# A change to a kernel

A Trainium2 kernel in Tile. Each change is traced through the code before it is run; then its result is given, and at the end why.

## The inputs

From the reference program:

~~~python
D_MODEL = 1024
BATCH = 1
SEQ = 1024
DEPTH = 2
N_MIXERS = 2
N_MLSTM_LAYERS = (DEPTH + 1) // 2
N_CONV_LAYERS = DEPTH // 2
MLSTM_INNER = 2 * D_MODEL
MLSTM_HEADS = 4
MLSTM_HEAD_DIM = MLSTM_INNER // MLSTM_HEADS
QKV_BLOCK = 4
MLSTM_CONV = 4
CHUNK = 64
CONF_KERNEL = 31
D_FF = 2816
FFN_CONV = 3
EPS = 1e-6
kernel_name = "hybrid_mlstm_conformer_convffn_adaln"
_first_inputs = setup_inputs
_narrow_inputs = setup_inputs
~~~

The reference program's inputs, by name, type and shape:

~~~text
x: float32 [1, 1024, 1024]
c: float32 [1, 1024]
ada_w: float32 [2, 1024, 6144]
ada_b: float32 [2, 6144]
norm_mix_g: float32 [2, 1024]
norm_ffn_g: float32 [2, 1024]
final_g: float32 [1024]
mlstm_w_up: float32 [1, 1024, 4096]
mlstm_conv_w: float32 [1, 4, 2048]
mlstm_conv_b: float32 [1, 2048]
mlstm_wq: float32 [1, 512, 4, 4]
mlstm_wk: float32 [1, 512, 4, 4]
mlstm_wv: float32 [1, 512, 4, 4]
mlstm_w_if: float32 [1, 6144, 8]
mlstm_b_if: float32 [1, 8]
mlstm_ln_w: float32 [1, 2048]
mlstm_skip: float32 [1, 2048]
mlstm_w_down: float32 [1, 2048, 1024]
conf_w_pw1: float32 [1, 1024, 2048]
conf_b_pw1: float32 [1, 2048]
conf_dw_w: float32 [1, 31, 1024]
conf_dw_b: float32 [1, 1024]
conf_ln_g: float32 [1, 1024]
conf_ln_b: float32 [1, 1024]
conf_w_pw2: float32 [1, 1024, 1024]
conf_b_pw2: float32 [1, 1024]
ffn_w_up: float32 [2, 1024, 5632]
ffn_conv_w: float32 [2, 3, 5632]
ffn_conv_b: float32 [2, 5632]
ffn_w_down: float32 [2, 2816, 1024]
~~~

## The kernel

This version passes the check below. Parts that the changes do not touch are left out, as marked.

~~~python
from contextlib import ExitStack
import concourse.bass as bass
import concourse.tile as tile
from concourse import mybir
from concourse._compat import with_exitstack
F32 = mybir.dt.float32
F32R = mybir.dt.float32r
AF = mybir.ActivationFunctionType
ALU = mybir.AluOpType
PSUM = bass.MemoryType.PSUM
DRAM = bass.MemoryType.DRAM
P = 128
D = 1024
S = 1024
DEPTH = 2
KB = D // P
HS = 512
NHALF = S // HS
INNER = 2048
IB = INNER // P
HEADS = 4
CB = IB // HEADS
DH = INNER // HEADS
NJ = S // P
FF = 2816
FB = FF // P
MK = 4
CK = 31
FK = 3
# ... lines 30 to 60 left out
for _name, _w in (("ident", P), ("posmask", P), ("mask4", 32), ("sel16", 8)):
    CON[_name] = (_n, _w)
    _n += _w
NCON = _n
NWX = 64 + 3 * 128
@with_exitstack
def trunk(ctx, tc, a):
    nc = tc.nc
    v, sc, gp, pe = nc.vector, nc.scalar, nc.gpsimd, nc.tensor
    dma = nc.sync.dma_start
    main = ctx.enter_context(tc.tile_pool(name="main", bufs=1))
    hpool = ctx.enter_context(tc.tile_pool(name="hpool", bufs=8))
    wpool = ctx.enter_context(tc.tile_pool(name="wpool", bufs=3))
# ... lines 74 to 79 stand in the diff
        return f"{s}_{uid[0]}"
    def ps(shape=(P, HS)):
        return psum.tile(list(shape), F32, tag="ps", name=nm("ps"), padded_shape=[P, HS])
    def t512(dt=F32, tag="t512"):
        return tpool.tile([P, HS], dt, tag=tag, name=nm(tag))
    par = main.tile([P, NPAR], F32, name="par")
    dma(par, a["par"])
    con = main.tile([P, NCON], F32, name="con")
    dma(con, a["con"])
    def pv(name, *idx):
        o, w = PAR[name]
        i = 0
        dims = {
            "ada_b": (DEPTH, 48),
            "gmix": (DEPTH, KB),
            "gffn": (DEPTH, KB),
            "mcw": (MK, IB),
            "fcw": (DEPTH, FK, 2 * FB),
            "fcb": (DEPTH, 2 * FB),
            "dww": (CK, KB),
        }.get(name, (w,))
        for n, k in zip(dims, idx):
            i = i * n + k
        left = 1
        for n in dims[len(idx):]:
            left *= n
            i *= n
        return par[:, o + i : o + i + left]
    def cv(name):
        o, w = CON[name]
        return con[:, o : o + w]
    ones = main.tile([P, P], F32, name="ones")
    gp.memset(ones, 1.0)
# ... lines 113 to 127 stand in the diff
    def scale_of(layer, which, k0, k1):
        g = pv("gmix" if which == 0 else "gffn", layer)
        b = 24 * which + 8
        v.scalar_tensor_tensor(
            sclA[:, layer, which, k0:k1], mod[:, layer, b + k0 : b + k1], 1.0, g[:, k0:k1], ALU.add, ALU.mult
        )
    def ada_part(layer, part):
        for k in range(KB):
            ada_block(layer, 8 * part + k)
        if part in (1, 4):
            scale_of(layer, part // 3, 0, KB)
# ... lines 139 to 184 stand in the diff
                A = sclA[:, layer, which, k : k + 1]
                sh = mod[:, layer, 24 * which + k : 24 * which + k + 1]
                t = t512()
                v.scalar_tensor_tensor(t, x[:, k, c0 : c0 + HS], A, r, ALU.mult, ALU.mult)
                hi = acts[k][:, 0, c0 : c0 + HS]
                sc.activation(hi, t, AF.Identity, bias=sh)
                v.scalar_tensor_tensor(
# ... lines 192 to 212 stand in the diff
        if halves_first:
            order = [(m, h) for h in range(NHALF) for m in range(KB)]
        for m, h in order:
            o = ps()
            n, last = 0, 3 * len(ws) - 1
            for w, pr in zip(ws, ins):
                for i, j in PASS:
                    pe.matmul(o, w[:, i, m * P : (m + 1) * P], pr[h][:, j, :], start=n == 0, stop=n == last)
# ... lines 221 to 259 stand in the diff
            m4 = keep.tile([P, 2, IB, 4], F32, name="m4")
# ... lines 261 to 267 stand in the diff
            for g in gst:
# ... lines 269 to 275 stand in the diff
                wif = [
                    wxt[:, IB * 16 + n * IB * 32 : IB * 16 + (n + 1) * IB * 32].rearrange(
                        "p (j g o) -> p j g o", j=IB, g=8
                    )
                    for n in range(3)
                ]
                wq = pv("wq").rearrange("p (j o) -> p j o", j=IB)
                wv = pv("wv").rearrange("p (j o) -> p j o", j=IB)
                def fold(out, wsmall, wide, n):
                    b = wsmall.rearrange("p j (u o) -> p j u o", u=1).broadcast_to([P, IB, n, 4])
                    v.tensor_tensor(wide, wide, b, ALU.mult)
                    v.tensor_reduce(out, wide, mybir.AxisListType.X, ALU.add)
                wk4 = mp.tile([P, IB, 4], F32, name="wk4", bufs=1)
                dma(wk4, a["wk"])
                g1 = mp.tile([P, IB, 8], F32, name="g1", bufs=1)
                g1k = mp.tile([P, IB, 8], F32, name="g1k", bufs=1)
                mm = mp.tile([P, IB, 4], F32, name="mm", bufs=1)
                fold(g1, wq, wif[0], 8)
                fold(g1k, wk4, wif[1], 8)
                v.tensor_tensor(g1, g1, g1k, ALU.add)
                fold(g2[:, :, 0:8], wv, wif[2], 8)
                v.tensor_reduce(g2[:, :, 8:9].rearrange("p j u -> p (j u)"), wv, mybir.AxisListType.X, ALU.add)
                fold(mm, wq, wkx, 4)
                v.tensor_scalar(mm, mm, float(DH) ** -0.5, None, ALU.mult)
                m4r = mp.tile([P, 2, IB, 4], F32R, name="m4r", bufs=1)
# ... lines 301 to 320 stand in the diff
                    for h in range(NHALF):
                        sl = slice(h * HS, (h + 1) * HS)
                        og = ps()
                        pe.matmul(og, gs, xr[h][:, 0], start=True, stop=False)
                        pe.matmul(og, gs, xr[h][:, 1], start=False, stop=True)
                        if j == 0:
                            v.tensor_copy(grow[:, sl], og[:16, :])
                        else:
                            v.tensor_tensor(grow[:, sl], og[:16, :], grow[:, sl], ALU.add)
                    bv = mp.tile([P, 137], F32, tag="bv", name=nm("bv"))
                    gp.tensor_tensor(
                        bv[:, 0:128].rearrange("p (n o) -> p n o", o=4),
                        wv[:, j : j + 1, :].broadcast_to([P, 32, 4]),
                        mask4.rearrange("p (n u) -> p n u", u=1).broadcast_to([P, 32, 4]),
                        ALU.mult,
                    )
                    gp.tensor_copy(bv[:, 128:137], g2[:, j, :])
                    vt = mp.tile([P, NJ, P], F32, tag="vt", name=nm("vt"))
                    hd, jj = divmod(j, CB)
                    for J0 in range(0, NJ, 3):
                        n = min(3, NJ - J0)
                        ov = ps()
                        for q in range(n):
                            t0 = MK - 1 + (J0 + q) * P
                            pe.matmul(
                                ov[:, q * 137 : (q + 1) * 137], u[:, t0 : t0 + P], bv, start=True, stop=True
                            )
                        o3 = ov[:, : n * 137].rearrange("p (q c) -> p q c", c=137)
                        sc.copy(vt[:, J0 : J0 + n, :], o3[:, :, 0:128])
                        gt = gtok[:, J0 : J0 + n, :]
                        if j == 0:
                            v.tensor_copy(gt, o3[:, :, 128:136])
                        else:
                            v.tensor_tensor(gt, gt, o3[:, :, 128:136], ALU.add)
                        vm = vmean[:, hd, J0 : J0 + n]
                        o1 = o3[:, :, 136:137].rearrange("p q u -> p (q u)")
                        if jj == 0:
                            v.tensor_copy(vm, o1)
# ... lines 359 to 367 stand in the diff
                for J in range(NJ):
                    pe.matmul(
                        og[:, J * 8 : (J + 1) * 8],
                        grow[:, J * P : (J + 1) * P],
                        cv("sel16")[:16],
                        start=True,
                        stop=True,
                    )
                v.tensor_tensor(gtok, gtok, og[:, : NJ * 8].rearrange("p (j g) -> p j g", g=8), ALU.add)
                gord = mp.tile([P, 8, NJ], F32, name="gord", bufs=1)
                v.tensor_tensor(
                    gord,
                    gtok.rearrange("p j g -> p g j"),
                    pv("bif").rearrange("p (g u) -> p g u", u=1).broadcast_to([P, 8, NJ]),
                    ALU.add,
                )
                R = HEADS * NJ
# ... lines 385 to 435 left out
                for d in range(1, NJ):
# ... lines 437 to 439 left out
                    src = kt[:, :, d - 1 : d - 1 + step * (n - 1) + 1 : step]
                    v.tensor_tensor(dst, src, row[:, 0, :, d - 1 : NJ - 1], ALU.add)
                ok = ps()
                pe.matmul(
                    ok[:, : HEADS * NJ * NJ],
                    ones[:1, :],
                    kt.rearrange("p h n -> p (h n)"),
                    start=True,
                    stop=True,
                )
                at = mp.tile([P, R], F32, name="gat", bufs=1)
                oa = ps()
                pe.transpose(oa[:, :R], A, ident[:R, :R])
                v.tensor_copy(at, oa[:, :R])
                v.tensor_tensor(
                    biases.rearrange("p h i j -> p (h i) j"),
                    ok[:, : HEADS * NJ * NJ].rearrange("p (r j) -> p r j", j=NJ),
# ... lines 457 to 520 stand in the diff
                cv("posmask").rearrange("p (u t) -> p u t", u=1).broadcast_to([P, nJ, P]),
                ALU.add,
            )
            qs = []
            for cc in range(CB):
# ... lines 526 to 633 stand in the diff
                    sg = t512()
                    sc.activation(sg, og, AF.Sigmoid, bias=pv("bpw1", KB + j))
                    us = u[:, CK - 1 + h * HS : CK - 1 + (h + 1) * HS]
                    v.scalar_tensor_tensor(us, oa, pv("bpw1", j), sg, ALU.add, ALU.mult)
                y = ys[j]
                sc.activation(y, u[:, CK - 1 :], AF.Identity, scale=pv("dww", CK - 1, j), bias=pv("dwb", j))
                for i in range(CK - 1):
                    v.scalar_tensor_tensor(y, u[:, i : i + S], pv("dww", i, j), y, ALU.mult, ALU.add)
            v.tensor_tensor(gb2, mod[:, L, 16:24], pv("bpw2"), ALU.mult)
            s8 = [hpool.tile([P, 2, S], F32R, tag="h", name=nm("cs")) for _ in range(KB)]
            for h in range(NHALF):
                sl = slice(h * HS, (h + 1) * HS)
                acc = t512()
                v.tensor_tensor(acc, ys[0][:, sl], ys[1][:, sl], ALU.add)
                for j in range(2, KB):
                    v.tensor_tensor(acc, acc, ys[j][:, sl], ALU.add)
                om = ps()
# ... lines 651 to 653 left out
                sq = t512()
                for j in range(KB):
                    v.tensor_tensor(ys[j][:, sl], ys[j][:, sl], mu, ALU.subtract)
                    if j == 0:
                        sc.activation(sq, ys[j][:, sl], AF.Square)
                    else:
                        s = t512()
                        sc.activation(s, ys[j][:, sl], AF.Square)
                        v.tensor_tensor(sq, sq, s, ALU.add)
                ov = ps()
                pe.matmul(ov, ones, sq, start=True, stop=True)
                r = t512()
                sc.activation(r, ov, AF.Sqrt, scale=1.0 / D, bias=epst)
                v.reciprocal(r, r)
                for j in range(KB):
                    y = ys[j][:, sl]
                    v.scalar_tensor_tensor(y, y, pv("clng")[:, j : j + 1], r, ALU.mult, ALU.mult)
# ... lines 671 to 705 stand in the diff
                o, x[:, k, c0 : c0 + HS], pv("gfin")[:, k : k + 1], r, ALU.mult, ALU.mult
            )
            dma(a["out"][:, k, c0 : c0 + HS], o)
def layout(inp):
    import numpy as np
    f = {k: np.asarray(t) for k, t in inp.items()}
    def col(t):
        t = t.reshape(-1, t.shape[-1])
        return t.reshape(t.shape[0], -1, P).transpose(2, 0, 1).reshape(P, -1)
    def blocks(w):
        k, m = w.shape
        return w.reshape(k // P, P, m // P, P).transpose(2, 1, 0, 3).reshape(m // P, P, k)
    def small(w):
        return w.reshape(IB, P, 4).transpose(1, 0, 2).reshape(P, IB * 4)
# ... lines 720 to 746 left out
    o = CON["mask4"][0]
# ... lines 748 to 751 left out
    wkx = np.broadcast_to(wk.reshape(IB, 32, 1, 16), (IB, 32, 4, 16)).reshape(IB, P, 16)
    wide = [wkx.transpose(1, 0, 2).reshape(P, -1)]
    wif = f["mlstm_w_if"][0].reshape(3, IB, 32, 4, 8).transpose(0, 1, 2, 4, 3)
    wif = np.broadcast_to(wif[:, :, :, None], (3, IB, 32, 4, 8, 4)).reshape(3, IB, P, 32)
    wide += [w.transpose(1, 0, 2).reshape(P, -1) for w in wif]
    arrays = {
        "x": f["x"][0].T.reshape(KB, P, S).transpose(1, 0, 2),
        "crep": np.broadcast_to(f["c"], (P, D)),
        "par": par,
        "con": con,
        "wk": small(wk).reshape(P, IB, 4),
# ... lines 763 to 772 stand in the diff
        "fdown": f["ffn_w_down"].reshape(DEPTH, FB, P, D),
    }
    return {k: np.ascontiguousarray(t) for k, t in arrays.items()}
def kernel(**inputs):
    import numpy as np
    import concourse.bacc as bacc
    from concourse.bass_utils import run_bass_kernel_spmd
    arrays = layout(inputs)
    nc = bacc.Bacc("TRN2", target_bir_lowering=False, num_devices=1)
    aps = {
        k: nc.dram_tensor(f"in_{k}", t.shape, mybir.dt.from_np(t.dtype), kind="ExternalInput").ap()
        for k, t in arrays.items()
    }
    aps["out"] = nc.dram_tensor("out_y", (P, KB, S), F32, kind="ExternalOutput").ap()
    with tile.TileContext(nc) as tc:
        trunk(tc, aps)
    r = run_bass_kernel_spmd(nc, [{f"in_{k}": t for k, t in arrays.items()}], core_ids=[0])
    y = r.results[0]["out_y"]
    return np.ascontiguousarray(y.transpose(1, 0, 2).reshape(D, S).T)[None]
~~~

## The check

Each version is built for the chip and then run in the instruction-level simulator with its race detector on. The run must end, and the outputs must be finite and agree with the reference within bounds. A version can fail by a data race, a semaphore race, a deadlock, NaN or inf, wrong values, a read of memory that it has not written, or a refusal by the build. The simulator fills memory that was never written with NaN and refuses most reads of bytes that still belong to an earlier tile. Tile gives a tile its slot at its first write; tiles of one tag take their slots in the order in which the code first writes them, while other ready work may be reordered; a deadlock over slots is found when the kernel is built.

## Change 1, to the kernel above

~~~diff
--- before.py
+++ after.py
@@ -74,6 +74,8 @@
     tpool = ctx.enter_context(tc.tile_pool(name="tpool", bufs=4))
     psum = ctx.enter_context(tc.tile_pool(name="psum", bufs=8, space=PSUM))
     dpool = ctx.enter_context(tc.tile_pool(name="dpool", bufs=1, space=DRAM))
+    def phase(name, bufs=1):
+        return tc.tile_pool(name=name, bufs=bufs, reuse_waits="tile")
     uid = [0]
     def nm(s):
         uid[0] += 1
@@ -113,15 +115,15 @@
     epst = main.tile([P, 1], F32, name="epst")
     gp.memset(epst, EPS)
     ident = cv("ident")
-    x = main.tile([P, KB, S], F32, name="x")
+    x_ = []
     mod = main.tile([P, DEPTH, 48], F32, name="mod")
     sclA = main.tile([P, DEPTH, 2, KB], F32, name="sclA")
-    crep_ = []
+    ada_ = []
     def raw_tile():
         return wpool.tile([P, 1024], F32, tag="raw", name=nm("raw"))
     def ada_block(layer, b):
-        crep = crep_[0]
-        w = raw_tile()
+        crep, pool = ada_
+        w = pool.tile([P, D], F32, tag="ada", name=nm("ada"), bufs=3)
         dma(w, a["ada"][layer, b])
         v.scalar_tensor_tensor(w, w, 1.0, crep, ALU.mult, ALU.mult, accum_out=mod[:, layer, b : b + 1])
         v.tensor_tensor(mod[:, layer, b : b + 1], mod[:, layer, b : b + 1], pv("ada_b", layer, b), ALU.add)
@@ -139,46 +141,58 @@
     def split(raw, out_hi, out_lo):
         sc.copy(out_hi, raw)
         v.tensor_tensor(out_lo, raw, out_hi.bitcast(F32), ALU.subtract)
-    def load_weight(src, tag, pool, bufs=3):
+    def load_weight(src, tag="wu", pool=wpool, bufs=3):
         r = raw_tile()
         dma(r, src)
         w = pool.tile([P, 2, 1024], F32R, tag=tag, name=nm(tag), bufs=bufs)
         split(r, w[:, 0], w[:, 1])
         return w
+    def load_weight_part(src, n):
+        r = raw_tile()
+        dma(r[:, : n * P], src)
+        w = wpool.tile([P, 2, 1024], F32R, tag="wu", name=nm("wu"))
+        split(r[:, : n * P], w[:, 0, : n * P], w[:, 1, : n * P])
+        return w
     PASS = ((0, 0), (0, 1), (1, 0))
-    def proj(w, acts, c0):
+    def proj_k(o, w, acts, c0, k, nk):
+        for n, (i, j) in enumerate(PASS):
+            pe.matmul(
+                o,
+                w[:, i, k * P : (k + 1) * P],
+                acts[k][:, j, c0 : c0 + HS],
+                start=k == 0 and n == 0,
+                stop=k == nk - 1 and n == 2,
+            )
+    def proj(w, acts, c0, nk=KB):
         o = ps()
-        n = 0
-        for k in range(KB):
-            for i, j in PASS:
-                pe.matmul(
-                    o,
-                    w[:, i, k * P : (k + 1) * P],
-                    acts[k][:, j, c0 : c0 + HS],
-                    start=n == 0,
-                    stop=n == 3 * KB - 1,
-                )
-                n += 1
+        for k in range(nk):
+            proj_k(o, w, acts, c0, k, nk)
         return o
-    def rms_scale(h):
+    def rms_scale(x, h, on_pe=False):
         c0 = h * HS
-        acc = t512()
-        sc.activation(acc, x[:, 0, c0 : c0 + HS], AF.Square)
-        for k in range(1, KB):
-            s = t512()
-            sc.activation(s, x[:, k, c0 : c0 + HS], AF.Square)
-            v.tensor_tensor(acc, acc, s, ALU.add)
         o = ps()
-        pe.matmul(o, ones, acc, start=True, stop=True)
+        if on_pe:
+            for k in range(KB):
+                s = t512()
+                sc.activation(s, x[:, k, c0 : c0 + HS], AF.Square)
+                pe.matmul(o, ones, s, start=k == 0, stop=k == KB - 1)
+        else:
+            acc = t512()
+            sc.activation(acc, x[:, 0, c0 : c0 + HS], AF.Square)
+            for k in range(1, KB):
+                s = t512()
+                sc.activation(s, x[:, k, c0 : c0 + HS], AF.Square)
+                v.tensor_tensor(acc, acc, s, ALU.add)
+            pe.matmul(o, ones, acc, start=True, stop=True)
         r = t512()
         sc.activation(r, o, AF.Sqrt, scale=1.0 / D, bias=epst)
         v.reciprocal(r, r)
         return r
-    def norm(layer, which, first=None):
+    def norm(x, layer, which, first=None):
         acts = [hpool.tile([P, 2, S], F32R, tag="h", name=nm("h")) for _ in range(KB)]
         for h in range(NHALF):
             c0 = h * HS
-            r = rms_scale(h)
+            r = rms_scale(x, h, on_pe=first is not None)
             for k in range(KB):
                 if first is not None and h == 0:
                     first(k)
@@ -192,21 +206,39 @@
                     acts[k][:, 1, c0 : c0 + HS], t, sh, hi.bitcast(F32), ALU.add, ALU.subtract
                 )
         return acts
-    def causal_conv(pool, o_halves, taps, bias, nk, out_tag):
-        u = pool.tile([P, nk - 1 + S], F32, tag="u", name=nm("u"))
+    def up_stream(srcs, acts, lead=3):
+        ws = {}
+        def load(i):
+            if i < len(srcs) and i not in ws:
+                ws[i] = load_weight(srcs[i])
+        for i in range(lead):
+            load(i)
+        for h in range(NHALF):
+            os = [ps() for _ in range(lead)]
+            for k in range(KB):
+                for i in range(lead):
+                    proj_k(os[i], ws[i], acts, h * HS, k, KB)
+            for i in range(lead):
+                yield i, h, os[i]
+        for i in range(lead, len(srcs)):
+            load(i)
+            load(i + 1)
+            for h in range(NHALF):
+                yield i, h, proj(ws[i], acts, h * HS)
+    def conv_tile(pool, nk):
+        u = pool.tile([P, nk - 1 + S], F32, tag="u", name=nm("u"), bufs=3)
         gp.memset(u[:, : nk - 1], 0.0)
-        outs = []
-        for h, o in enumerate(o_halves):
-            c0 = h * HS
-            sc.copy(u[:, nk - 1 + c0 : nk - 1 + c0 + HS], o)
-            c = pool.tile([P, HS], F32, tag=out_tag, name=nm(out_tag), bufs=4)
-            sc.activation(c, o, AF.Identity, scale=taps[nk - 1], bias=bias)
-            for i in range(nk - 2, -1, -1):
-                v.scalar_tensor_tensor(c, u[:, i + c0 : i + c0 + HS], taps[i], c, ALU.mult, ALU.add)
-            outs.append(c)
-        return outs, u
+        return u
+    def causal_conv(pool, u, o, h, taps, bias, nk, bufs):
+        c0 = h * HS
+        sc.copy(u[:, nk - 1 + c0 : nk - 1 + c0 + HS], o)
+        c = pool.tile([P, HS], F32, tag="c", name=nm("c"), bufs=bufs)
+        sc.activation(c, o, AF.Identity, scale=taps[nk - 1], bias=bias)
+        for i in range(nk - 2, -1, -1):
+            v.scalar_tensor_tensor(c, u[:, i + c0 : i + c0 + HS], taps[i], c, ALU.mult, ALU.add)
+        return c
     def residual(o, gate, m, c0):
-        xs = x[:, m, c0 : c0 + HS]
+        xs = x_[0][:, m, c0 : c0 + HS]
         v.scalar_tensor_tensor(xs, o, gate, xs, ALU.mult, ALU.add)
     def down_chunk(ws, ins, layer, part, halves_first=False):
         order = [(m, h) for m in range(KB) for h in range(NHALF)]
@@ -221,39 +253,36 @@
                     n += 1
             residual(o, mod[:, layer, 8 * part + m : 8 * part + m + 1], m, h * HS)
     def ffn(layer, acts):
-        with tc.tile_pool(name=nm("ffn"), bufs=2, reuse_waits="tile") as fp:
-            chunk = []
-            pend = None
+        with phase(nm("ffn"), 2) as fp:
             def flush(c, last):
                 ws = [load_weight(a["fdown"][layer, j], "wd", fp) for j, _ in c]
                 down_chunk(ws, [p for _, p in c], layer, 5, halves_first=last)
-            for j in range(FB):
-                cs = []
-                for b in (j, FB + j):
-                    w = load_weight(a["fup"][layer, b], "wu", fp)
-                    o = [proj(w, acts, h * HS) for h in range(NHALF)]
-                    taps = [pv("fcw", layer, i, b) for i in range(FK)]
-                    c, _ = causal_conv(fp, o, taps, pv("fcb", layer, b), FK, "c")
-                    cs.append(c)
-                pr = []
-                for h in range(NHALF):
-                    g, val = cs[0][h], cs[1][h]
+            order = [b for j in range(FB) for b in (j, FB + j)]
+            u, c, p = {}, {}, {}
+            ready = []
+            for i, h, o in up_stream([a["fup"][layer, b] for b in order], acts):
+                b = order[i]
+                if h == 0:
+                    u[b] = conv_tile(fp, FK)
+                taps = [pv("fcw", layer, t, b) for t in range(FK)]
+                c[b, h] = causal_conv(fp, u[b], o, h, taps, pv("fcb", layer, b), FK, 4)
+                j = b % FB
+                if (j, h) in c and (FB + j, h) in c:
+                    g, val = c.pop((j, h)), c.pop((FB + j, h))
                     sc.activation(g, g, AF.Silu)
                     v.tensor_tensor(val, g, val, ALU.mult)
-                    p = fp.tile([P, 2, HS], F32R, tag="p", name=nm("p"), bufs=5)
-                    split(val, p[:, 0], p[:, 1])
-                    pr.append(p)
-                chunk.append((j, pr))
-                if pend is not None:
-                    flush(pend, False)
-                    pend = None
-                if len(chunk) == 2:
-                    pend, chunk = chunk, []
-            flush(pend, True)
-    def mlstm(acts, keep, es1):
-        L = 0
+                    p[j, h] = fp.tile([P, 2, HS], F32R, tag="p", name=nm("p"), bufs=4)
+                    split(val, p[j, h][:, 0], p[j, h][:, 1])
+                    if h == NHALF - 1:
+                        ready.append((j, [p.pop((j, q)) for q in range(NHALF)]))
+                        if len(ready) == 3:
+                            flush(ready[:2], False)
+                            ready = ready[2:]
+            flush(ready, True)
+    def mlstm(acts, keep, k1, es1):
         xc_d = [dpool.tile([P, S], F32, name=f"xc_d{j}") for j in range(IB)]
         sz_d = [dpool.tile([P, S], F32, name=f"sz_d{j}") for j in range(IB)]
+        hn_d = [dpool.tile([P, S], F32, name=f"hn_d{j}") for j in range(IB)]
         v_d = [dpool.tile([NJ, P, DH], F32, name=f"v_d{h}") for h in range(HEADS)]
         rows_d = dpool.tile([2, HEADS, S], F32, name="rows_d")
         if True:
@@ -261,7 +290,6 @@
             biases = keep.tile([P, HEADS, NJ, NJ], F32, name="biases")
             vmean = keep.tile([P, HEADS, NJ], F32, name="vmean")
             mask4 = cv("mask4")
-            k1 = es1.enter_context(tc.tile_pool(name="mk1", bufs=1, reuse_waits="tile"))
             g2 = k1.tile([P, IB, 9], F32, name="g2")
             g1r = k1.tile([P, 2, IB, 8], F32R, name="g1r")
             gst = [k1.tile([P, P], F32R, name=f"gst{i}") for i in range(2)]
@@ -269,7 +297,7 @@
                 gp.memset(g.bitcast(F32), 0.0)
             grow = k1.tile([16, S], F32, name="grow")
             gtok = k1.tile([P, NJ, 8], F32, name="gtok")
-            with tc.tile_pool(name="m0", bufs=1, reuse_waits="tile") as mp:
+            with phase("m0", 1) as mp:
                 wxt = mp.tile([P, IB * 4 * 4 + 3 * IB * 8 * 4], F32, name="wxt")
                 dma(wxt, a["wx"])
                 wkx = wxt[:, : IB * 16].rearrange("p (j i o) -> p j i o", j=IB, i=4)
@@ -301,20 +329,9 @@
                 split(mm, m4r[:, 0], m4r[:, 1])
                 v.tensor_copy(m4, m4r.bitcast(F32))
                 split(g1, g1r[:, 0], g1r[:, 1])
-            with tc.tile_pool(name="m1", bufs=2, reuse_waits="tile") as mp:
-                for j in range(IB):
-                    w = load_weight(a["mup"][j], "wu", k1)
-                    o = [proj(w, acts, h * HS) for h in range(NHALF)]
-                    taps = [pv("mcw", i, j) for i in range(MK)]
-                    c, u = causal_conv(mp, o, taps, pv("mcb", j), MK, "c")
-                    xc = mp.tile([P, S], F32, tag="xc", name=nm("xc"))
-                    xr = []
-                    for h in range(NHALF):
-                        sl = slice(h * HS, (h + 1) * HS)
-                        sc.activation(xc[:, sl], c[h], AF.Silu)
-                        xr.append(mp.tile([P, 2, HS], F32R, tag="xr", name=nm("xr"), bufs=3))
-                        split(xc[:, sl], xr[h][:, 0], xr[h][:, 1])
-                    dma(xc_d[j], xc)
+            stream = up_stream([a["mup"][j] for j in range(2 * IB)], acts, 2)
+            with phase("m1", 2) as mp:
+                def post(j, u, xc, xr):
                     gs = gst[j % 2]
                     gp.tensor_copy(gs[:, 0:8], g1r[:, 0, j, :].bitcast(F32))
                     gp.tensor_copy(gs[:, 8:16], g1r[:, 1, j, :].bitcast(F32))
@@ -359,9 +376,29 @@
                         else:
                             v.tensor_tensor(vm, vm, o1, ALU.add)
                     dma(v_d[hd][:, :, jj * P : (jj + 1) * P].rearrange("j s c -> s j c"), vt)
-                    for b in range(2):
-                        ada_block(0, 16 + 2 * j + b)
-            with tc.tile_pool(name="m1g", bufs=2, reuse_waits="tile") as mp:
+                us, xcs, xrs = {}, {}, {}
+                for i, h, o in stream:
+                    if h == 0:
+                        us[i] = conv_tile(mp, MK)
+                        xcs[i] = mp.tile([P, S], F32, tag="xc", name=nm("xc"))
+                        xrs[i] = []
+                    taps = [pv("mcw", t, i) for t in range(MK)]
+                    c = causal_conv(mp, us[i], o, h, taps, pv("mcb", i), MK, 3)
+                    xc = xcs[i][:, h * HS : (h + 1) * HS]
+                    sc.activation(xc, c, AF.Silu)
+                    xr = mp.tile([P, 2, HS], F32R, tag="xr", name=nm("xr"), bufs=4)
+                    split(xc, xr[:, 0], xr[:, 1])
+                    xrs[i].append(xr)
+                    if h == NHALF - 1:
+                        dma(xc_d[i], xcs[i])
+                        if i:
+                            post(i - 1, us.pop(i - 1), xcs.pop(i - 1), xrs.pop(i - 1))
+                        for b in range(2):
+                            ada_block(0, 16 + 2 * i + b)
+                        if i == IB - 1:
+                            break
+                post(i, us.pop(i), xcs.pop(i), xrs.pop(i))
+            with phase("m1g", 2) as mp:
                 scale_of(0, 1, 0, KB)
                 v.tensor_scalar(vmean, vmean, -1.0 / DH, None, ALU.mult)
                 og = ps()
@@ -457,64 +494,69 @@
                     at.rearrange("p (r u) -> p r u", u=1).broadcast_to([P, R, NJ]),
                     ALU.add,
                 )
-                for j in range(IB):
-                    w = load_weight(a["mup"][IB + j], "wu", k1)
-                    sz = mp.tile([P, S], F32, tag="xc", name=nm("sz"))
-                    for h in range(NHALF):
-                        o = proj(w, acts, h * HS)
-                        sc.activation(sz[:, h * HS : (h + 1) * HS], o, AF.Silu)
-                    dma(sz_d[j], sz)
-                    for b in range(3):
-                        ada_block(1, 3 * j + b)
+                for i, h, o in stream:
+                    j = i - IB
+                    if h == 0:
+                        sz = mp.tile([P, S], F32, tag="sz", name=nm("sz"))
+                    sc.activation(sz[:, h * HS : (h + 1) * HS], o, AF.Silu)
+                    if h == NHALF - 1:
+                        dma(sz_d[j], sz)
+                        for b in range(3):
+                            ada_block(1, 3 * j + b)
                 scale_of(1, 0, 0, KB)
                 scale_of(1, 1, 0, KB)
             es1.close()
-            with tc.tile_pool(name="m2", bufs=2, reuse_waits="tile") as mp:
-                def heads():
-                    for h in range(HEADS):
-                        mlstm_head(mp, h, xc_d, sz_d, v_d, rows_d, m4, biases, vmean)
-                heads()
-    def mlstm_head(mp, hd, xc_d, sz_d, v_d, rows_d, m4, biases, vmean):
-        L = 0
+            with phase("m2", 2) as mp:
+                attention(mp, xc_d, v_d, hn_d, rows_d, m4, biases, vmean)
+        return hn_d, xc_d, sz_d
+    def attention(mp, xc_d, v_d, hn_d, rows_d, m4, biases, vmean):
         mask4 = cv("mask4")
-        xr = []
-        ms = []
-        for cc in range(CB):
-            j = hd * CB + cc
-            r = raw_tile()
-            dma(r, xc_d[j])
-            t = hpool.tile([P, 2, S], F32R, tag="h", name=nm("xck"))
-            split(r, t[:, 0], t[:, 1])
-            xr.append(t)
-            m = mp.tile([P, 2, P], F32R, tag="ms", name=nm("ms"), bufs=4)
-            for i in range(2):
-                gp.tensor_tensor(
-                    m[:, i].rearrange("p (n o) -> p n o", o=4),
-                    m4[:, i, j : j + 1, :].broadcast_to([P, 32, 4]),
-                    mask4.rearrange("p (n u) -> p n u", u=1).broadcast_to([P, 32, 4]),
-                    ALU.mult,
-                )
-            ms.append(m)
-        vr = []
-        for I2 in range(NJ // 2):
-            r = raw_tile()
-            r3 = r.rearrange("p (i c) -> p i c", i=2)
-            dma(r3, v_d[hd][2 * I2 : 2 * I2 + 2].rearrange("i s c -> s i c"))
-            t = hpool.tile([P, 2, 2, DH], F32R, tag="h", name=nm("vr"))
-            for i in range(2):
-                I = 2 * I2 + i
-                b = vmean[:, hd, I : I + 1]
-                sc.activation(t[:, 0, i], r3[:, i], AF.Identity, bias=b)
-                v.scalar_tensor_tensor(t[:, 1, i], r3[:, i], b, t[:, 0, i].bitcast(F32), ALU.add, ALU.subtract)
-            vr.append(t)
-        for hf in range(NHALF):
+        nJ = HS // P
+        heads, units = {}, {}
+        def load_keys(hd):
+            xr, ms = [], []
+            for cc in range(CB):
+                j = hd * CB + cc
+                m = mp.tile([P, 2, P], F32R, tag="ms", name=nm("ms"), bufs=4)
+                for i in range(2):
+                    gp.tensor_tensor(
+                        m[:, i].rearrange("p (n o) -> p n o", o=4),
+                        m4[:, i, j : j + 1, :].broadcast_to([P, 32, 4]),
+                        mask4.rearrange("p (n u) -> p n u", u=1).broadcast_to([P, 32, 4]),
+                        ALU.mult,
+                    )
+                ms.append(m)
+                r = raw_tile()
+                dma(r, xc_d[j])
+                t = hpool.tile([P, 2, S], F32R, tag="h", name=nm("xck"))
+                split(r, t[:, 0], t[:, 1])
+                xr.append(t)
+            heads[hd] = [xr, ms, None]
+        def load_values(hd):
+            vr = []
+            for I2 in range(NJ // 2):
+                r = raw_tile()
+                r3 = r.rearrange("p (i c) -> p i c", i=2)
+                dma(r3, v_d[hd][2 * I2 : 2 * I2 + 2].rearrange("i s c -> s i c"))
+                pool, tag = ((wpool, "wu"), (mp, "vr"))[I2 % 2]
+                t = pool.tile([P, 2, 2, DH], F32R, tag=tag, name=nm("vr"), bufs=3)
+                for i in range(2):
+                    I = 2 * I2 + i
+                    b = vmean[:, hd, I : I + 1]
+                    sc.activation(t[:, 0, i], r3[:, i], AF.Identity, bias=b)
+                    v.scalar_tensor_tensor(
+                        t[:, 1, i], r3[:, i], b, t[:, 0, i].bitcast(F32), ALU.add, ALU.subtract
+                    )
+                vr.append(t)
+            heads[hd][2] = vr
+        def queries(hd, hf):
+            xr, ms, _ = heads[hd]
             c0 = hf * HS
-            nJ = HS // P
-            mr = mp.tile([P, HS], F32, tag="mr", name=nm("mr"), bufs=1)
+            mr = mp.tile([P, HS], F32, tag="mr", name=nm("mr"))
             dma(mr, rows_d[0, hd : hd + 1, c0 : c0 + HS].broadcast_to([P, HS]))
-            grep = mp.tile([P, HS], F32, tag="grep", name=nm("grep"), bufs=1)
+            grep = mp.tile([P, HS], F32, tag="grep", name=nm("grep"))
             dma(grep, rows_d[1, hd : hd + 1, c0 : c0 + HS].broadcast_to([P, HS]))
-            mdg = mp.tile([P, nJ, P], F32, tag="mdg", name=nm("mdg"), bufs=1)
+            mdg = mp.tile([P, nJ, P], F32, tag="mdg", name=nm("mdg"))
             v.tensor_tensor(
                 mdg,
                 mr.rearrange("p (j t) -> p j t", t=P),
@@ -526,108 +568,161 @@
                 oq = ps()
                 for n, (i, j) in enumerate(PASS):
                     pe.matmul(oq, ms[cc][:, i], xr[cc][:, j, c0 : c0 + HS], start=n == 0, stop=n == 2)
-                q = mp.tile([P, 2, HS], F32R, tag="q", name=nm("q"), bufs=4)
+                q = mp.tile([P, 2, HS], F32R, tag="q", name=nm("q"), bufs=6)
                 split(oq, q[:, 0], q[:, 1])
                 qs.append(q)
-            nI = nJ * (hf + 1)
-            num = [None] * CB
-            acc = mp.tile([P, HS], F32, tag="acc", name=nm("acc"), bufs=1)
-            for I in range(nI):
-                vlo = max(0, (I - nJ * hf) * P)
-                tlo = min(vlo, HS - 256)
-                so = ps()
-                n = 0
-                for cc in range(CB):
-                    for i, j in PASS:
-                        pe.matmul(
-                            so[:, tlo:],
-                            xr[cc][:, i, I * P : (I + 1) * P],
-                            qs[cc][:, j, tlo:],
-                            start=n == 0,
-                            stop=n == 3 * CB - 1,
-                        )
-                        n += 1
-                w = mp.tile([P, HS], F32, tag="w", name=nm("w"), bufs=2)
-                for J in range(vlo // P, nJ):
-                    Jg = nJ * hf + J
-                    src = mdg[:, J, :] if Jg == I else mr[:, J * P : (J + 1) * P]
-                    sc.activation(
-                        w[:, J * P : (J + 1) * P], src, AF.Exp, scale=-1.0, bias=biases[:, hd, I, Jg : Jg + 1]
+            units[hd, hf] = dict(mr=mr, grep=grep, mdg=mdg, qs=qs, pt={})
+        def span(hf, I):
+            vlo = max(0, (I - nJ * hf) * P)
+            return vlo, min(vlo, HS - 256)
+        def scores(hd, hf, I):
+            xr = heads[hd][0]
+            un = units[hd, hf]
+            vlo, tlo = span(hf, I)
+            so = ps()
+            n = 0
+            for cc in range(CB):
+                for i, j in PASS:
+                    pe.matmul(
+                        so[:, tlo:],
+                        xr[cc][:, i, I * P : (I + 1) * P],
+                        un["qs"][cc][:, j, tlo:],
+                        start=n == 0,
+                        stop=n == 3 * CB - 1,
                     )
-                v.tensor_tensor(w[:, vlo:], so[:, vlo:], w[:, vlo:], ALU.mult)
-                pt = mp.tile([P, 2, HS], F32R, tag="pt", name=nm("pt"), bufs=3)
-                if tlo < vlo:
-                    gp.memset(pt[:, :, tlo:vlo].bitcast(F32), 0.0)
-                split(w[:, vlo:], pt[:, 0, vlo:], pt[:, 1, vlo:])
-                if I == 0:
-                    gp.tensor_copy(acc, w)
-                else:
-                    gp.tensor_tensor(acc[:, vlo:], acc[:, vlo:], w[:, vlo:], ALU.add)
-                if I == 0:
-                    num = [ps() for _ in range(CB)]
-                for cc in range(CB):
-                    for n, (i, j) in enumerate(PASS):
-                        pe.matmul(
-                            num[cc][:, tlo:],
-                            vr[I // 2][:, i, I % 2, cc * P : (cc + 1) * P],
-                            pt[:, j, tlo:],
-                            start=I == 0 and n == 0,
-                            stop=I == nI - 1 and n == 2,
-                        )
+                    n += 1
+            w = mp.tile([P, HS], F32, tag="w", name=nm("w"), bufs=2)
+            for J in range(vlo // P, nJ):
+                Jg = nJ * hf + J
+                src = un["mdg"][:, J, :] if Jg == I else un["mr"][:, J * P : (J + 1) * P]
+                sc.activation(
+                    w[:, J * P : (J + 1) * P], src, AF.Exp, scale=-1.0, bias=biases[:, hd, I, Jg : Jg + 1]
+                )
+            v.tensor_tensor(w[:, vlo:], so[:, vlo:], w[:, vlo:], ALU.mult)
+            pt = mp.tile([P, 2, HS], F32R, tag="pt", name=nm("pt"), bufs=3)
+            if tlo < vlo:
+                gp.memset(pt[:, :, tlo:vlo].bitcast(F32), 0.0)
+            split(w[:, vlo:], pt[:, 0, vlo:], pt[:, 1, vlo:])
+            if I == 0:
+                un["acc"] = mp.tile([P, HS], F32, tag="acc", name=nm("acc"))
+                gp.tensor_copy(un["acc"], w)
+            else:
+                acc = un["acc"][:, vlo:]
+                gp.tensor_tensor(acc, acc, w[:, vlo:], ALU.add)
+            un["pt"][I] = pt
+        def values(hd, hf, I):
+            vr = heads[hd][2]
+            un = units[hd, hf]
+            _, tlo = span(hf, I)
+            if I == 0:
+                un["num"] = [ps() for _ in range(CB)]
+            pt = un["pt"].pop(I)
+            for cc in range(CB):
+                for n, (i, j) in enumerate(PASS):
+                    pe.matmul(
+                        un["num"][cc][:, tlo:],
+                        vr[I // 2][:, i, I % 2, cc * P : (cc + 1) * P],
+                        pt[:, j, tlo:],
+                        start=I == 0 and n == 0,
+                        stop=I == nJ * (hf + 1) - 1 and n == 2,
+                    )
+        def evacuate(hd, hf):
+            un = units[hd, hf]
+            sq = un["sq"] = t512()
+            un["nsb"] = []
+            for cc in range(CB):
+                t = mp.tile([P, HS], F32, tag="nsb", name=nm("nsb"), bufs=4)
+                sc.copy(t, un["num"][cc])
+                un["nsb"].append(t)
+                s = sq if cc == 0 else t512()
+                sc.activation(s, t, AF.Square)
+                if cc:
+                    v.tensor_tensor(sq, sq, s, ALU.add)
+        def finish(hd, hf):
+            un = units.pop((hd, hf))
             od = ps()
-            pe.matmul(od, ones, acc, start=True, stop=True)
+            pe.matmul(od, ones, un["acc"], start=True, stop=True)
+            ov = ps()
+            pe.matmul(ov, ones, un["sq"], start=True, stop=True)
             dg = t512()
             sc.activation(dg, od, AF.Abs)
-            v.tensor_tensor(dg, dg, grep, ALU.max)
+            v.tensor_tensor(dg, dg, un["grep"], ALU.max)
             sc.activation(dg, dg, AF.Square, scale=EPS ** 0.5)
-            sq = t512()
-            sc.activation(sq, num[0], AF.Square)
-            for cc in range(1, CB):
-                s = t512()
-                sc.activation(s, num[cc], AF.Square)
-                v.tensor_tensor(sq, sq, s, ALU.add)
-            ov = ps()
-            pe.matmul(ov, ones, sq, start=True, stop=True)
             v.scalar_tensor_tensor(dg, ov, 1.0 / DH, dg, ALU.mult, ALU.add)
             sc.activation(dg, dg, AF.Sqrt)
             v.reciprocal(dg, dg)
-            outs = []
             for cc in range(CB):
-                j = hd * CB + cc
-                sx = mp.tile([P, HS], F32, tag="sx", name=nm("sx"))
-                dma(sx, xc_d[j][:, c0 : c0 + HS])
-                sz = mp.tile([P, HS], F32, tag="sz", name=nm("sz"))
-                dma(sz, sz_d[j][:, c0 : c0 + HS])
-                sc.activation(sx, sx, AF.Identity, scale=pv("skip", j))
-                o1 = t512()
-                v.tensor_tensor(o1, num[cc], dg, ALU.mult)
-                v.scalar_tensor_tensor(o1, o1, pv("lnw", j), sx, ALU.mult, ALU.add)
-                v.tensor_tensor(o1, o1, sz, ALU.mult)
-                p = mp.tile([P, 2, HS], F32R, tag="o", name=nm("o"), bufs=4)
-                split(o1, p[:, 0], p[:, 1])
-                outs.append(p)
-            for m2 in range(KB // 2):
-                w = load_weight(a["mdown"][hd, m2], "wd", mp, 2)
-                for mi in range(2):
-                    m = 2 * m2 + mi
-                    o = ps()
-                    n = 0
-                    for cc in range(CB):
-                        for i, j in PASS:
-                            cl = cc * 256 + mi * P
-                            pe.matmul(o, w[:, i, cl : cl + P], outs[cc][:, j, :], start=n == 0, stop=n == 11)
-                            n += 1
-                    residual(o, mod[:, L, 16 + m : 17 + m], m, c0)
+                t = un["nsb"][cc]
+                v.tensor_tensor(t, t, dg, ALU.mult)
+                dma(hn_d[hd * CB + cc][:, hf * HS : (hf + 1) * HS], t)
+        items = [(hd, hf, I) for hd in range(HEADS) for hf in range(NHALF) for I in range(nJ * (hf + 1))]
+        LAG = 2
+        load_keys(0)
+        load_values(0)
+        queries(0, 0)
+        done = None
+        for n in range(len(items) + LAG):
+            if n < len(items):
+                scores(*items[n])
+            if n + 2 < len(items):
+                hd, hf, I = items[n + 2]
+                if I == 0:
+                    queries(hd, hf)
+                if (hf, I) == (1, 0) and hd + 1 < HEADS:
+                    load_keys(hd + 1)
+                if (hf, I) == (1, 3) and hd + 1 < HEADS:
+                    load_values(hd + 1)
+            if n >= LAG:
+                hd, hf, I = items[n - LAG]
+                values(hd, hf, I)
+                if done:
+                    finish(*done)
+                    done = None
+                if I == nJ * (hf + 1) - 1:
+                    evacuate(hd, hf)
+                    done = (hd, hf)
+        finish(*done)
+    def mlstm_down(hn_d, xc_d, sz_d):
+        L = 0
+        x = x_[0]
+        for k in range(KB):
+            dma(x[:, k, :], a["x"][:, k, :])
+        with phase("m3", 6) as mp:
+            def gated(j, pool, tag, bufs):
+                t = pool.tile([P, 2, S], F32R, tag=tag, name=nm("go"), bufs=bufs)
+                for h in range(NHALF):
+                    sl = slice(h * HS, (h + 1) * HS)
+                    hn, xc, sz = (mp.tile([P, HS], F32, tag="ld", name=nm("ld")) for _ in range(3))
+                    dma(hn, hn_d[j][:, sl])
+                    dma(xc, xc_d[j][:, sl])
+                    dma(sz, sz_d[j][:, sl])
+                    sc.activation(xc, xc, AF.Identity, scale=pv("skip", j))
+                    v.scalar_tensor_tensor(hn, hn, pv("lnw", j), xc, ALU.mult, ALU.add)
+                    v.tensor_tensor(hn, hn, sz, ALU.mult)
+                    split(hn, t[:, 0, sl], t[:, 1, sl])
+                return t
+            for k0, k1, pool, tag, bufs in ((0, 8, hpool, "h", 8), (8, 14, mp, "go", 6)):
+                g = [gated(j, pool, tag, bufs) for j in range(k0, k1)]
+                for m in range(KB):
+                    w = load_weight(a["mdown"][m]) if k0 == 0 else load_weight_part(a["mdown2"][m], 6)
+                    for h in range(NHALF):
+                        o = proj(w, g, h * HS, k1 - k0)
+                        residual(o, mod[:, L, 16 + m : 17 + m], m, h * HS)
+            g = [gated(j, hpool, "h", 8) for j in range(14, 16)]
+            ws = [load_weight(a["mdown3"][j]) for j in range(2)]
+            down_chunk(
+                ws, [[t[:, :, h * HS : (h + 1) * HS] for h in range(NHALF)] for t in g], L, 2, halves_first=True
+            )
     def conformer(acts):
         L = 1
-        with tc.tile_pool(name="conf", bufs=2, reuse_waits="tile") as cp:
+        with phase("conf", 2) as cp:
             gb2 = cp.tile([P, KB], F32, name="gb2", bufs=1)
             ys = [cp.tile([P, S], F32, name=f"cy{j}", bufs=1) for j in range(KB)]
             for j in range(KB):
                 u = cp.tile([P, CK - 1 + S], F32, tag="cu", name=nm("cu"))
                 gp.memset(u[:, : CK - 1], 0.0)
-                wa = load_weight(a["pw1"][j], "wu", cp)
-                wg = load_weight(a["pw1"][KB + j], "wu", cp)
+                wa = load_weight(a["pw1"][j])
+                wg = load_weight(a["pw1"][KB + j])
                 for h in range(NHALF):
                     oa = proj(wa, acts, h * HS)
                     og = proj(wg, acts, h * HS)
@@ -671,35 +766,42 @@
                     sc.activation(y, y, AF.Silu, bias=pv("clnb")[:, j : j + 1])
                     split(y, s8[j][:, 0, sl], s8[j][:, 1, sl])
                 for m in range(KB):
-                    xs = x[:, m, sl]
+                    xs = x_[0][:, m, sl]
                     v.tensor_scalar(xs, xs, gb2[:, m : m + 1], None, ALU.add)
             for m in range(KB):
-                w = load_weight(a["pw2"][m], "wu", cp)
+                w = load_weight(a["pw2"][m])
                 for h in range(NHALF):
                     o = proj(w, s8, h * HS)
                     residual(o, mod[:, L, 16 + m : 17 + m], m, h * HS)
-    for k in range(KB):
-        dma(x[:, k, :], a["x"][:, k, :])
     def first(k):
         ada_block(0, 8 + k)
         ada_block(0, k)
         scale_of(0, 0, k, k + 1)
     es0, es1 = ExitStack(), ExitStack()
-    keep = es0.enter_context(tc.tile_pool(name="mkeep", bufs=1, reuse_waits="tile"))
-    k0 = es1.enter_context(tc.tile_pool(name="k0", bufs=1, reuse_waits="tile"))
-    crep = k0.tile([P, D], F32, name="crep")
+    keep = es0.enter_context(phase("mkeep"))
+    mk1 = es1.enter_context(phase("mk1"))
+    crep = mk1.tile([P, D], F32, name="crep")
     dma(crep, a["crep"])
     sc.activation(crep, crep, AF.Silu)
-    crep_.append(crep)
-    acts = norm(0, 0, first)
-    mlstm(acts, keep, es1)
+    ada_.extend((crep, mk1))
+    with phase("x0") as xp:
+        x0 = xp.tile([P, KB, S], F32, name="x0")
+        for h in range(NHALF):
+            for k in range(KB):
+                dma(x0[:, k, h * HS : (h + 1) * HS], a["x"][:, k, h * HS : (h + 1) * HS])
+        acts = norm(x0, 0, 0, first)
+    spilled = mlstm(acts, keep, mk1, es1)
     es0.close()
-    ffn(0, norm(0, 1))
-    conformer(norm(1, 0))
-    ffn(1, norm(1, 1))
+    xpool = ctx.enter_context(phase("xpool"))
+    x_.append(xpool.tile([P, KB, S], F32, name="x"))
+    x = x_[0]
+    mlstm_down(*spilled)
+    ffn(0, norm(x, 0, 1))
+    conformer(norm(x, 1, 0))
+    ffn(1, norm(x, 1, 1))
     for h in range(NHALF):
         c0 = h * HS
-        r = rms_scale(h)
+        r = rms_scale(x, h)
         for k in range(KB):
             o = t512()
             v.scalar_tensor_tensor(
@@ -763,10 +865,9 @@
         "wx": np.concatenate(wide, axis=1),
         "ada": f["ada_w"].transpose(0, 2, 1).reshape(DEPTH, 48, P, D),
         "mup": blocks(f["mlstm_w_up"][0]),
-        "mdown": f["mlstm_w_down"][0]
-        .reshape(HEADS, CB, P, KB // 2, 256)
-        .transpose(0, 3, 2, 1, 4)
-        .reshape(HEADS, KB // 2, P, CB * 256),
+        "mdown": blocks(f["mlstm_w_down"][0][:1024]),
+        "mdown2": blocks(f["mlstm_w_down"][0][1024:1792]),
+        "mdown3": f["mlstm_w_down"][0][1792:].reshape(2, P, D),
         "pw1": blocks(f["conf_w_pw1"][0]),
         "pw2": blocks(f["conf_w_pw2"][0]),
         "fup": np.stack([blocks(w) for w in f["ffn_w_up"]]),
~~~

### Trace

1. Hunks in order.
- `phase` wraps `tile_pool` with `reuse_waits="tile"`.
- `x` moves from `main` to `x0` (pool `x0`), then to `xpool`. `ada_block` takes tag `ada`, 3 slots in `mk1`.
- `load_weight` defaults to tag `wu` in `wpool` (3 × 8 KiB). `load_weight_part` and `proj_k` are new.
- `rms_scale` may sum on the PE.
- `up_stream`, `conv_tile` and a per-half `causal_conv` replace the old conv.
- `ffn`: `p` goes from 5 to 4 slots, `u` to 3.
- m1/m1g share one generator, and `post` lags one block.
- `attention` is pipelined with LAG 2, writing `hn_d`. `mlstm_down` is new.
- `layout` splits `mdown` into three.

2. Does the early `break` lose the generator? `stream` keeps a reference, so the second `for` resumes it. The break is at i=15, h=1. The next value is i=16, h=0, and `j = i - IB` is 0. Yields start (0,0),(1,0),(0,1),(1,1), then in pairs. All i from 0 to 31 appear, so `ada_block(0, 16..47)` and `ada_block(1, 0..47)` are complete.

3. m1 slots. `u` has 3: u0, u1, then u2 in the third. u3 needs u0, last read in `post(0)`, which is coded at i=1. `xr` has 4: (0,0),(1,0),(0,1),(1,1). Then xr(2,0) needs `post(0)`, coded earlier. The last `post(15)` stands after the loop. `wu`: weights 0, 1, 2 fill three slots, and weight 3 waits for weight 0, whose readers are already coded. Closed.

4. `ffn` slots: does `p` with 4 slots deadlock? `flush(ready[:2], False)` runs at `len(ready) == 3`, so p[2,0] and p[2,1] are coded before the readers of p[0..1]. Both splits must wait for that flush. What does flush need? Weights in `wd` (3 slots, 2 used), `raw`, and `ps` tiles, and the two p pairs already written.
- Earlier `ps` tiles drain into `u` and `c`. While blocked, `c` holds at most c(2,0), c(2,1), c(24,0), c(24,1), which is four of 4.
- No flush operand depends on p[2,*]. Other ready work may be reordered past the blocked splits, so flush frees four slots. There is no cycle.
- The end: j=20 flushes 18 and 19, j=21 leaves [20,21], and the final flush has two. The initial lead of 3 keeps three `u` live in 3 slots.

5. Attention slots. `q` has 6, 4 per unit. For an hf=0 unit, `queries` of the next unit comes at its n=2. q0 and q1 find slots; q2 and q3 wait for the unit's last score at n=3. In tag order `ps` sees so(2), oq0..oq3, four `num`, od, ov, so(3). Held: oq2, oq3 and four `num`, six banks; od and ov make eight.
- Can od and ov drain before so(3)? They need `acc`, `sq` and `grep` of the finished unit and a `t512`, none of which depends on so(3). They drain, and so(3) gets a bank.
- `num` of the prior unit is freed by `sc.copy(t, un["num"][cc])`, coded one trip before the new `num`.
- `grep` has 2 slots: the third unit's DMA waits for `finish`, coded after it. `finish` needs nothing from that DMA. Closed.

6. Values and keys. `load_values(hd+1)` at (1,3) writes vr0' and vr1' into free third slots. vr2' waits for vr[0], last read at I=1, and vr3' for vr[1], last read at I=3. Those `values` calls need neither tile, and only two `raw` slots are held meanwhile. `load_keys(hd+1)` follows `queries(hd,1)`, the last reader of `ms`. `hpool` holds 4+4 `xck`.

7. Numbers. hf=0, I=3: vlo=384, tlo=256. The memset fills 256..384 of `pt` and the split fills 384 onward, while matmuls read from 256. I=0 has vlo=0, so `acc` and `num` start over the whole width; `start` clears the bank there only. `evacuate`/`finish`/`gated` give num·dg·lnw + skip·xc, times sz, the old formula.

8. Down projection. `blocks(w[:1024])` has shape (8,128,1024) with [m,p,k·128+c], as `proj_k` indexes it. `mdown2` covers 768 rows, six blocks, and the part load fills 768 columns; nk=6 reads just these. `mdown3` is rows 1792..2047 as (2,128,1024), read by `down_chunk` with `m * P`, part 2, gate 16+m. Blocks 0–7, 8–13 and 14–15 cover 16. `x` is loaded by DMA before the first residual, and `hn_d` has all 16 blocks × 2 halves written.

9. SBUF space. The Trainium skill's SBUF page gives about 208 KiB usable per partition (212992 bytes).
- Base: `hpool` 65536, `raw` 12288, `wu` 24576, `tpool` 8192. `main` is about 6368, with NPAR summed as 1032 from the printed names; its table is left out. Sum 116960.
- m2: ms 4096, vr 24576, mr 4096, grep 4096, mdg 4096, q 24576, w 4096, pt 12288, acc 4096, nsb 8192, total 94208. `keep` adds 1664. Total 212832, which just fits.
- m3: 12288+49152+32768 over base gives 211168. ffn: 24576+8192+16384+12384+32768 over base gives 211264. m1 gives about 194432.
The m2 margin is thin and rests partly on left-out lines; the printed lines fit.

10. Engine legality. `gp` touches only SBUF tiles (`acc`, `w`, `pt`, `ms`, `bv` among them). PSUM readers are `sc` and `v`, as the Trainium skill's PSUM page demands. The PE sum in `rms_scale` runs start at k=0 to stop at k=7 in one bank of its own. New DRAM tiles come from `dpool`, so their reads are ordered after their writes. `xpool` opens after m2 and `keep` close, with tile-wise reuse waits.

11. Weighing. No printed line yields wrong values or an unwritten read. The riskiest access is the write of p[2,0] ahead of its releasing flush, closed because `flush(ready[:2], False)` reads only the older tiles. The leading residual risk is a build refusal for space in m2, where the margin is thin. The forecast is a pass.

Verdict before the run: it passes the check (chance of passing: 81 in 100).

### Result

The version passed the check.

## Why change 1 passed

A near version was refused by the build:

~~~text
ValueError: Not enough space for pool "m2" with 97 kb per partition, max_allocated=0 in MemoryType.SB. There was 92 kb per partition left
  Pool allocated at kernel.py:509
  line 889, in kernel: trunk(tc, aps)
~~~

From that version to this one:

~~~diff
--- before.py
+++ after.py
@@ -518,5 +518,5 @@
             for cc in range(CB):
                 j = hd * CB + cc
-                m = mp.tile([P, 2, P], F32R, tag="ms", name=nm("ms"), bufs=5)
+                m = mp.tile([P, 2, P], F32R, tag="ms", name=nm("ms"), bufs=4)
                 for i in range(2):
                     gp.tensor_tensor(
@@ -592,5 +592,5 @@
                     )
                     n += 1
-            w = mp.tile([P, HS], F32, tag="w", name=nm("w"), bufs=3)
+            w = mp.tile([P, HS], F32, tag="w", name=nm("w"), bufs=2)
             for J in range(vlo // P, nJ):
                 Jg = nJ * hf + J
@@ -632,5 +632,5 @@
             un["nsb"] = []
             for cc in range(CB):
-                t = mp.tile([P, HS], F32, tag="nsb", name=nm("nsb"), bufs=5)
+                t = mp.tile([P, HS], F32, tag="nsb", name=nm("nsb"), bufs=4)
                 sc.copy(t, un["num"][cc])
                 un["nsb"].append(t)
~~~

The tightest place is space in pool `m2`. Its slots, in bytes per partition:
- `ms` 4 × 1024
- `vr` 3 × 8192
- `mr`, `grep`, `mdg`, `w` and `acc` 2 × 2048 each
- `q` 6 × 4096
- `pt` 3 × 4096
- `nsb` 4 × 2048

The sum is 94208, exactly 92 KiB. The deciding rule comes from the message: a pool is refused when its slots exceed the space left. It gave "92 kb per partition left".

The lines that keep it inside are `tag="ms"` with `bufs=4`, `tag="w"` with `bufs=2` and `tag="nsb"` with `bufs=4`. The near version had 5, 3 and 5. That adds 1024 + 2048 + 2048 = 5120 bytes, so 99328, which is the 97 kb in the message.

The smaller counts do not starve the loop. `evacuate` holds four `nsb`, and `finish` frees them a trip later. `queries` reads all four `ms` of a head before `load_keys(hd + 1)` follows it. `w` is consumed within `scores`.

Order over slots also holds in `ffn`: p[2,0] and p[2,1] wait for `flush(ready[:2], False)`, which of tag `p` reads only older tiles.

On a chip. No chip run of this version is shown, and a pass in the simulator leaves that open.

The trace in hindsight. The forecast was right. Step 9 decided it: 94208 recounts, and about 212,800 − 116960 − 1664 leaves about 94,200, 92 KiB, in line with the 92 kb of the message. Its `main` figure rested on left-out tables; the build settles the thin-margin doubt. Step 5's "four `num`, od, ov, so(3)" for any hf=0 unit fails for the first one: `done` is set at n=5 and `finish` first runs at n=6, after so(3). It holds for hd 1 to 3, and its slot argument stands. Step 5 is also wrong that the third unit's `grep` DMA waits for a `finish` coded after it: `finish(0, 0)` is coded at n=6 and `queries(1, 0)` at n=10. That order occurs only for the hf=1 units of hd 1 to 3, and there `finish` needs nothing from that DMA, so no cycle follows. The result also settles the slot-cycle doubts of steps 3 to 6 for the build.

To carry over. When a rewrite deepens the buffering of a pool, add up its slots in bytes beside every pool open with it, and check that the reduced slot counts still cover the tiles held live until their readers are coded, or that the readers which free a slot need nothing from the tile that waits for it.
